# A change to a kernel

A Trainium2 kernel in raw Bass. Each change is traced through the code before it is run; then its result is given, and at the end why.

## The inputs

From the reference program:

~~~python
D_MODEL = 1024
BATCH = 1
SEQ = 256
DEPTH = 2
GRID_W = 64
CTX_LEN = 256
N_MIXERS = 2
EPS = 1e-6
MLA_HEADS = 16
Q_LORA = 512
KV_LORA = 256
QK_NOPE = 64
QK_ROPE = 32
V_HEAD = 64
ROPE_THETA = 10000.0
Q_BLOCK = 128
SSD_EXPAND = 2
SSD_INNER = SSD_EXPAND * D_MODEL
SSD_HEADDIM = 64
SSD_HEADS = SSD_INNER // SSD_HEADDIM
SSD_GROUPS = 4
SSD_STATE = 128
SSD_CONV = 5
SSD_CONV_DIM = SSD_INNER + 2 * SSD_GROUPS * SSD_STATE
SSD_IN_DIM = SSD_INNER + SSD_CONV_DIM + 2 * SSD_HEADS
CHUNK = 128
FFN_HIDDEN = ((8 * D_MODEL // 3 + 255) // 256) * 256
kernel_name = "hybrid_mla_ssd_diffusion_block"
_drawn_inputs = setup_inputs
def setup_inputs(seed: int = 0) -> dict:
    key = jax.random.key(seed)
    ks = jax.random.split(key, 32)
    NA = (DEPTH + 1) // 2
    NB = DEPTH // 2
    f32 = jnp.float32
    nrm = lambda k, shape, s: jax.random.normal(k, shape, f32) * s
    gain = lambda k, shape: 1.0 + 0.02 * jax.random.normal(k, shape, f32)
    dt0 = jnp.exp(jax.random.uniform(ks[22], (NB, 2, SSD_HEADS), f32, math.log(1e-3), math.log(1e-1)))
    return {
        "x": nrm(ks[0], (BATCH, SEQ, D_MODEL), 1.0),
        "c": nrm(ks[1], (BATCH, D_MODEL), 1.0),
        "ctx": nrm(ks[2], (BATCH, CTX_LEN, D_MODEL), 1.0),
        "c_ctx": nrm(ks[3], (D_MODEL,), 1.0),
        "ada_w": nrm(ks[4], (DEPTH, D_MODEL, 6 * D_MODEL), D_MODEL ** -0.5),
        "ada_b": nrm(ks[5], (DEPTH, 6 * D_MODEL), 0.02),
        "norm_mix": gain(ks[6], (DEPTH, D_MODEL)),
        "norm_ffn": gain(ks[7], (DEPTH, D_MODEL)),
        "ffn_w1": nrm(ks[8], (DEPTH, D_MODEL, FFN_HIDDEN), D_MODEL ** -0.5),
        "ffn_w3": nrm(ks[9], (DEPTH, D_MODEL, FFN_HIDDEN), D_MODEL ** -0.5),
        "ffn_w2": nrm(ks[10], (DEPTH, FFN_HIDDEN, D_MODEL), FFN_HIDDEN ** -0.5),
        "mla_w_in": nrm(ks[11], (NA, D_MODEL, Q_LORA + KV_LORA + QK_ROPE), D_MODEL ** -0.5),
        "mla_q_norm": gain(ks[12], (NA, Q_LORA)),
        "mla_w_uq": nrm(ks[13], (NA, Q_LORA, MLA_HEADS * (QK_NOPE + QK_ROPE)), Q_LORA ** -0.5),
        "mla_kv_norm": gain(ks[14], (NA, KV_LORA)),
        "mla_w_ukv": nrm(ks[15], (NA, KV_LORA, MLA_HEADS * (QK_NOPE + V_HEAD)), KV_LORA ** -0.5),
        "mla_w_o": nrm(ks[16], (NA, MLA_HEADS * V_HEAD, D_MODEL), (MLA_HEADS * V_HEAD) ** -0.5),
        "ssd_w_in": nrm(ks[17], (NB, D_MODEL, SSD_IN_DIM), D_MODEL ** -0.5),
        "ssd_conv_w": nrm(ks[18], (NB, SSD_CONV, SSD_CONV_DIM), SSD_CONV ** -0.5),
        "ssd_conv_b": nrm(ks[19], (NB, SSD_CONV_DIM), 0.02),
        "ssd_dt_bias": dt0 + jnp.log(-jnp.expm1(-dt0)),
        "ssd_a_log": jnp.log(jax.random.uniform(ks[20], (NB, 2, SSD_HEADS), f32, 1.0, 16.0)),
        "ssd_d": gain(ks[21], (NB, SSD_HEADS)),
        "ssd_norm": gain(ks[23], (NB, SSD_INNER)),
        "ssd_w_o": nrm(ks[24], (NB, SSD_INNER, D_MODEL), SSD_INNER ** -0.5),
        "final_norm": gain(ks[25], (D_MODEL,)),
    }
def setup_inputs(seed=0):
    import zlib
    import numpy as np
    out = dict(_drawn_inputs(seed))
    spreads = {}
    factors = {'norm_mix': 4.543,
     'norm_ffn': 2.882,
     'mla_q_norm': 8.0,
     'mla_kv_norm': 8.0,
     'ssd_conv_b': 25.156,
     'ssd_d': 64.0,
     'ssd_norm': 36.174,
     'final_norm': 8.308}
    for name, (base, spread) in spreads.items():
        noise = np.random.default_rng([zlib.crc32(name.encode()), seed]).standard_normal(out[name].shape)
        drawn = base * np.exp(spread * noise) if base else spread * noise
        out[name] = __import__('jax').numpy.asarray(drawn.astype(out[name].dtype))
    for name, factor in factors.items():
        out[name] = (out[name] * factor).astype(out[name].dtype)
    return out
~~~

## The kernel

This version passes the check below. Parts that the changes do not touch are left out, as marked.

~~~python
import numpy as np
D = 1024
CTX = 256
LAT = 256
TOK = CTX + LAT
KD = D // 128
HEADS = 16
ROPE = 32
QKD = 96
KQ = 512 // 128
KKV = 256 // 128
HID = 2816
KH = HID // 128
SH = 32
GH = 8
GROUPS = 4
GW = GH * 64
INNER = 2048
KI = INNER // 128
# ... lines 20 to 30 left out
A0 = 0
# ... lines 32 to 38 left out
BC = G0 + 3 * KD + 4
# ... lines 40 to 43 left out
F1 = SO + 2 * KD
G1 = F1 + 2 * KH
NBLK = G1 + 3 * KD
RING = 4
PT_BANK = (5, 6, 2)
def g0(m):
    return G0 + 3 * m + 2 * min(m, 2)
# ... lines 51 to 54 left out
        cols[n], cols[n + 1] = 512, 128
    cols[DT] = 512
    return cols
COLS = block_cols()
NORM_K = [8, 2, 4, 8, 8, 16, 8, 8]
NB = [sum(NORM_K[:w]) for w in range(len(NORM_K) + 1)]
NORM_BANK = [6, 7, 6, 6, 6, 6, 6, 6]
STATE_TILES = (((0, 0), (1, 2), (2, 4)), ((0, 1), (1, 3), (3, 5)))
def late(t, k):
    return t >= k if isinstance(t, int) else True
def program(nc, a, out):
    import concourse.bass as bass
# ... lines 67 to 70 left out
    MUL, ADD, SUB = ALU.mult, ALU.add, ALU.subtract
    ds = bass.ds
    with ExitStack() as fixed:
        def sb(name, shape, dt=f32, stack=fixed):
            return stack.enter_context(nc.sbuf_tensor(name, shape, dt))
        def sem(name):
            return fixed.enter_context(nc.semaphore(name))
        X = sb("residual", [128, KD, TOK])
        raw = [sb(f"raw{i}", [128, 1024]) for i in range(RING)]
        wh = [sb(f"w_hi{i}", [128, 1024], f32r) for i in range(RING)]
        wl = [sb(f"w_lo{i}", [128, 1024], f32r) for i in range(RING)]
        T = sb("scratch", [128, 8, 512])
# ... lines 83 to 85 left out
        ones = sb("ones", [128, 128])
# ... lines 87 to 92 left out
        bank = [fixed.enter_context(nc.psum_tensor(f"bank{i}", [128, 512], f32)) for i in range(8)]
# ... lines 94 to 96 left out
            Hmh, Hml = (sb(f"mla_h_{p}", [128, KD, TOK], f32r, ph) for p in ("hi", "lo"))
# ... lines 98 to 100 left out
            cnh, cnl = (sb(f"c_normed_{p}", [128, KQ + KKV, TOK], f32r, ph) for p in ("hi", "lo"))
            qf = sb("q_f32", [128, TOK], f32, ph)
            qh, ql = (sb(f"q_{p}", [128, TOK], f32r, ph) for p in ("hi", "lo"))
            kh, kl = (sb(f"k_{p}", [128, TOK], f32r, ph) for p in ("hi", "lo"))
            vh, vl = (sb(f"v_{p}", [128, 4, 64 * HEADS], f32r, ph) for p in ("hi", "lo"))
            vsh, vsl = (sb(f"v_head_{p}", [128, 2, 4, 64], f32r, ph) for p in ("hi", "lo"))
            P, rtmp = T[:, 5:8, :], T[:, 4, 0:LAT]
            PTh, PTl = (sb(f"probs_t_{p}", [128, 6, 256], f32r, ph) for p in ("hi", "lo"))
            mx, nm, ssum, rs_ = (sb(f"softmax_{p}", [128, 4], f32, ph) for p in ("max", "negmax", "sum", "inv"))
        with ExitStack() as ph:
            H0h, H0l = (sb(f"ffn0_h_{p}", [128, KD, TOK], f32r, ph) for p in ("hi", "lo"))
            U0h, U0l = (sb(f"ffn0_hidden_{p}", [128, KH, TOK], f32r, ph) for p in ("hi", "lo"))
        with ExitStack() as ph:
            xtok = sb("x_tok", [128, 4, INNER], f32, ph)
            Bth, Btl = (sb(f"B_tok_{p}", [128, 4, GROUPS, 128], f32r, ph) for p in ("hi", "lo"))
            CTh, CTl = (sb(f"C_T_{p}", [128, GROUPS, LAT], f32r, ph) for p in ("hi", "lo"))
            zs = sb("z_gate", [128, KI, LAT], f32, ph)
# ... lines 118 to 123 left out
            cbf, cbb = X[:, :, 0:128], X[:, :, 128:256]
            with ExitStack() as ph2:
                H1h, H1l = (sb(f"ssd_h_{p}", [128, KD, TOK], f32r, ph2) for p in ("hi", "lo"))
                up = sb("conv_in", [128, 2, 2, 260], f32, ph2)
                dtw = sb("dt_work", [128, 6, 256], f32, ph2)
                dtT = sb("dt_T", [64, TOK], f32, ph2)
# ... lines 130 to 135 stand in the diff
                E = sb("decay", [128, GH, 128], f32, ph2)
                xgh, xgl = (sb(f"x_group_{p}", [128, 2, GW], f32r, ph2) for p in ("hi", "lo"))
                Y = sb("y_tok", [128, 4, GW], f32, ph2)
                Wh, Wl = (sb(f"W_{p}", [128, GH, 128], f32r, ph2) for p in ("hi", "lo"))
            with ExitStack() as ph2:
                Hyh, Hyl = (sb(f"y_{p}", [128, KI, LAT], f32r, ph2) for p in ("hi", "lo"))
        with ExitStack() as ph:
            H2h, H2l = (sb(f"ffn1_h_{p}", [128, KD, LAT], f32r, ph) for p in ("hi", "lo"))
            U1h, U1l = (sb(f"ffn1_hidden_{p}", [128, KH, LAT], f32r, ph) for p in ("hi", "lo"))
            yout = sb("y_out", [128, KD, LAT], f32, ph)
        raw_loaded = [sem(f"raw_loaded{i}") for i in range(RING)]
        w_hi, w_lo, w_used = sem("w_hi"), sem("w_lo"), sem("w_used")
        par_in, x_in, inputs_in = sem("par_in"), sem("x_in"), sem("inputs_in")
# ... lines 149 to 154 stand in the diff
        q_cp, rope_part, q_rope, q_hi, q_lo = sem("q_copied"), sem("rope_part"), sem("q_roped"), sem("q_hi_"), sem("q_lo_")
        k_hi, k_lo, v_hi, v_lo, v_mm, v_cp = sem("k_hi_"), sem("k_lo_"), sem("v_hi_"), sem("v_lo_"), sem("v_mm"), sem("v_cp")
        dt_cp, dt_tr = sem("dt_copied"), sem("dt_turned")
        s_mm, maxed, nmax, exp_done, rcp, p_norm = (sem(x) for x in ("scores_mm", "maxed", "negmax", "exp_done", "sum_inv", "p_norm"))
        pt_mm, pt_hi, pt_lo, o_mm, o_hi, o_lo = (sem(x) for x in ("pt_mm", "pt_hi", "pt_lo", "o_mm", "o_hi_", "o_lo_"))
        added = sem("added")
        silu_done, hid_f, hid_hi, hid_lo = (sem(x) for x in ("silu_done", "hid_f", "hid_hi", "hid_lo"))
        up_zero, conv_up, conv_init, conv_tap, conv_y, conv_tr, conv_ev, conv_hi, ct_hi, ct_lo = (sem(x) for x in (
            "up_zero", "conv_up", "conv_init", "conv_tap", "conv_y", "conv_tr", "conv_ev", "conv_hi", "ct_hi", "ct_lo"))
        dt_dve, dt_act, cum_mm, cum_exp = (sem(x) for x in ("dt_dve", "dt_act", "cum_mm", "cum_exp"))
        masks_r, dta_hi, w6_done = sem("masks_r_done"), sem("dta_parts"), sem("state_w_done")
        cb_mm, cb_done = sem("cb_mm"), sem("cb_done")
        xs_f, xs_hi, xs_lo, st_mm = (sem(x) for x in ("xs_f", "xs_hi_", "xs_lo_", "states_mm"))
        st_hi, st_dec, st_sum, st_lo, off_mm = (sem(x) for x in ("st_hi", "st_dec", "st_sum", "st_lo", "off_mm"))
        mk_hi, mk_lo, dec_mm, dec_exp, gb, gd, wf, W_hi, W_lo = (sem(x) for x in (
            "masked_hi", "masked_lo", "dec_mm", "dec_exp", "g_backward", "g_done", "w_f32", "W_hi_", "W_lo_"))
        off_rd, y_off = sem("off_read"), sem("y_off_done")
        xg_hi, xg_lo, dg_mm, dx, yx, y_done, yt_mm, yt_done = (sem(x) for x in (
            "xg_hi_", "xg_lo_", "diag_mm", "dx", "y_dx", "y_done", "yt_mm", "yt_done"))
        out_done, stored = sem("out_done"), sem("stored")
        block = fixed.enter_context(nc.Block())
        @block.sync
        def _(sp):
            def load(n, s, dst_cols, src):
                if late(n, RING):
                    sp.wait_ge(w_lo, n - RING + 1)
                sp.dma_start(raw[s % RING][:, 0:dst_cols], src).then_inc(raw_loaded[s % RING], 16)
# ... lines 182 to 192 left out
            sp.dma_start(X[:, :, :], a["xT"]).then_inc(x_in, 16)
# ... lines 194 to 235 left out
            with sp.Fori(0, 2) as i:
                for u in range(4):
                    for r, (k0, k1) in enumerate(K3):
                        load(G1 + 12 * i + 3 * u + r, G1 + 3 * u + r, 128 * (k1 - k0), one("w2", 8 + 4 * i + u)[:, 128 * k0:128 * k1])
            for k in range(KD):
                sp.wait_ge(out_done, k + 1)
                sp.dma_start(out[:, k, :], yout[:, k, :]).then_inc(stored, 16)
            sp.wait_ge(stored, 16 * KD)
        @block.gpsimd
# ... lines 245 to 250 stand in the diff
                    pool.wait_ge(o_mm, i - 1)
                nc.gpsimd.tensor_tensor(P[:, 0, :], P[:, 0, :], rs_[:, 0:1].to_broadcast([128, 512]), MUL).then_inc(p_norm, 1)
                nc.gpsimd.tensor_copy(vsh[:, u, :, :], vh[:, :, ds(64 * i, 64)])
                nc.gpsimd.tensor_copy(vsl[:, u, :, :], vl[:, :, ds(64 * i, 64)]).then_inc(v_cp, 1)
                pool.wait_ge(rcp, 3 * i + 2)
                nc.gpsimd.tensor_tensor(P[:, 1, :], P[:, 1, :], rs_[:, 1:2].to_broadcast([128, 512]), MUL).then_inc(p_norm, 1)
                pool.wait_ge(rcp, 3 * i + 3)
                nc.gpsimd.tensor_tensor(P[:, 2, :].rearrange("p (a k) -> p a k", a=2), P[:, 2, :].rearrange("p (a k) -> p a k", a=2),
                                        rs_[:, 2:4].unsqueeze(2).to_broadcast([128, 2, 256]), MUL).then_inc(p_norm, 1)
            pool.wait_ge(v_lo, 8)
            for i in range(2):
                scale_probs(i, i)
# ... lines 263 to 268 stand in the diff
                nc.gpsimd.memset(up[:, u, :, 0:2], 0.0).then_inc(up_zero, 1)
                nc.gpsimd.memset(up[:, u, :, 258:260], 0.0).then_inc(up_zero, 1)
            def per_head(ap, w):
                return ap.unsqueeze(2).to_broadcast([128, GH, w])
            def weigh_x(e):
                g, d_ = divmod(e, 2)
                for s, (tt, row) in enumerate(STATE_TILES[d_]):
# ... lines 276 to 278 left out
                    nc.gpsimd.tensor_tensor(
                        xsf[s].rearrange("p (h d) -> p h d", d=64),
                        xtok[:, tt, GW * g:GW * g + GW].rearrange("p (h d) -> p h d", d=64),
                        per_head(w6[:, row, GH * g:GH * g + GH], 64), MUL).then_inc(xs_f, 1)
            def mask(m, d_):
# ... lines 284 to 286 left out
                nc.gpsimd.tensor_tensor(mh[:, :, :], tabv(("le", "ge")[d_]).unsqueeze(1).to_broadcast([128, GH, 128]),
                                        per_head(dtAh[:, c, 32 * d_ + GH * g:32 * d_ + GH * g + GH], 128), MUL).then_inc(mk_hi, 1)
            def backward(m):
# ... lines 290 to 292 left out
                nc.gpsimd.tensor_tensor(
                    T[:, 4:6, :].rearrange("p a (h q) -> p (a h) q", q=128),
                    cbb[:, 4 * c + g, :].unsqueeze(1).to_broadcast([128, GH, 128]),
                    per_head(dt[:, 2 + c, 32 + GH * g:32 + GH * g + GH], 128), MUL).then_inc(gb, 1)
            def skip(m):
                g, c = divmod(m, 2)
                if m >= 1:
                    pool.wait_ge(yx, m)
                nc.gpsimd.tensor_tensor(
                    T[:, 7, :].rearrange("p (h d) -> p h d", d=64),
                    xtok[:, 2 + c, GW * g:GW * g + GW].rearrange("p (h d) -> p h d", d=64),
                    per_head(rows[:, 128 + GH * g:128 + GH * g + GH], 64), MUL).then_inc(dx, 1)
# ... lines 305 to 307 left out
                nc.gpsimd.tensor_tensor(y, y, T[:, 7, :], ADD).then_inc(yx, 1)
# ... lines 309 to 324 left out
            for m in range(8):
# ... lines 326 to 328 left out
                    mask(m + 2, 1)
                skip(m)
# ... lines 331 to 336 stand in the diff
            def hi(n, s):
                if isinstance(n, int) and n >= NBLK:
                    return
                act.wait_ge(raw_loaded[s % RING], 4 * (n - s % RING) + 16)
                if late(n, RING):
                    act.wait_ge(w_used, n - RING + 1)
                c = COLS[s]
# ... lines 344 to 351 stand in the diff
                square(w, m, X[:, m, c0:TOK])
            def rms(w, n, dim):
                act.wait_ge(sq_used, NB[w + 1])
                if w >= 1:
                    act.wait_ge(inv, w)
                A(T[:, 4, 0:n], bank[NORM_BANK[w]][:, 0:n], ACT.Sqrt, bias=eps[:, 0:1], scale=1.0 / dim).then_inc(root, 1)
            def his(w, groups, hdst, shift):
                t0 = groups[0][1]
                for k in range(NORM_K[w]):
                    act.wait_ge(nv, NB[w] + k + 1)
                    for g, (m, c0, c1) in enumerate(groups):
                        v = T[:, 2 + k % 2, c0 - t0:c1 - t0]
                        if shift is None:
                            ins = A(hdst(k, c0, c1), v, ACT.Copy)
                        else:
                            ins = A(hdst(k, c0, c1), v, ACT.Identity, bias=shift(k, m))
                    ins.then_inc(nhi, 1)
            act.wait_ge(par_in, 16)
            A(sc[:, :, :], par[:, 0:16].rearrange("p (s k) -> p s k", s=2), ACT.Silu).then_inc(silu_c, 1)
            act.wait_ge(silu_c, 1)
# ... lines 372 to 383 stand in the diff
            rms(0, TOK, D)
            his(0, both, lambda k, c0, c1: Hmh[:, k, c0:c1], lambda k, m: mod[0][:, k, m:m + 1])
            whole = [(0, 0, TOK)]
            for t in range(7):
                act.wait_ge(w_used, IN + t + 1)
                if t == 2:
                    A(kf[64:96, :], bank[0][64:96, :], ACT.Copy).then_inc(proj_out, 1)
                else:
                    c = t if t < 2 else t - 1
                    square(1 if t < 2 else 2, c if t < 2 else c - 2, bank[t % 2][:, :])
                    A(cq[:, c, :], bank[t % 2][:, :], ACT.Copy).then_inc(proj_out, 1)
                hi(IN + t + RING, IN + t + RING)
                if t == 2:
                    act.wait_ge(kr_done, 1)
                    A(kh[64:96, :], kf[64:96, :], ACT.Copy).then_inc(kr_hi, 1)
# ... lines 399 to 401 left out
            for g in range(8):
# ... lines 403 to 408 left out
                A(vh[:, g // 2, 512 * (g % 2):512 * (g % 2) + 512], bank[2 + g % 4][:, :], ACT.Copy).then_inc(v_hi, 1)
# ... lines 410 to 412 left out
            def project(i, n, s, between):
# ... lines 414 to 417 left out
                A(qf[0:QKD, :], bank[0][0:QKD, :], ACT.Copy).then_inc(q_cp, 1)
                act.wait_ge(w_used, n + 2)
                A(kh[0:64, :], bank[1][0:64, :], ACT.Copy).then_inc(k_hi, 1)
                between()
                act.wait_ge(q_rope, i + 1)
                A(qh[0:QKD, :], qf[0:QKD, :], ACT.Copy).then_inc(q_hi, 1)
# ... lines 424 to 503 left out
            def conv(t, n, s, u, kind):
# ... lines 505 to 529 left out
                A(y, acc, ACT.Silu).then_inc(conv_y, 1)
                if kind in "BC":
                    g, dst = t % 4, BTh if kind == "B" else CTh
                    act.wait_ge(conv_y, t + 1)
                    A(dst[:, g, :], T[:, 2 + u, 256:512], ACT.Copy).then_inc(ct_hi, 1)
            for t in range(8):
                conv(t, BC + t, BC + t, t % 2, "BC"[t // 4])
                if 1 <= t <= 4:
                    act.wait_ge(conv_tr, t)
                    A(Bth[:, :, t - 1, :], bank[3 - t % 2][:, :].rearrange("p (t n) -> p t n", n=128), ACT.Copy).then_inc(conv_hi, 1)
            act.wait_ge(w_used, DT + 1)
            A(dtT[:, :], bank[4][0:64, :], ACT.Copy).then_inc(dt_cp, 1)
# ... lines 542 to 544 left out
            A(W[:, 2, :], W[:, 1, :], ACT.Exp, scale=-1.0).then_inc(dt_act, 1)
            A(rows[:, 64:128], rows[:, 64:128], ACT.Exp).then_inc(dt_act, 1)
            act.wait_ge(dt_dve, 3)
            A(W[:, 4, :], W[:, 3, :], ACT.Ln).then_inc(dt_act, 1)
# ... lines 549 to 554 left out
            with act.Fori(0, 4) as i:
                for u in range(4):
                    act.wait_ge(w_used, ZS + 4 * i + u + 1)
                    A(zs[:, ds(4 * i + u, 1), :].rearrange("p o t -> p (o t)"), bank[4 + u % 2][:, 0:LAT], ACT.Silu).then_inc(conv_y, 1)
                    hi(ZS + 4 * i + u + 4, ZS + u + 4)
            act.wait_ge(cum_mm, 1)
            A(et[:, :], bank[6][:, 0:384], ACT.Exp).then_inc(cum_exp, 1)
            def weighed_hi(e):
                for i in range(3 * e, 3 * e + 3):
# ... lines 564 to 566 left out
                    A(xsh[:, i % 3, :], xsf[i % 3], ACT.Copy).then_inc(xs_hi, 1)
            def mask(m, d_):
# ... lines 569 to 571 left out
                for h in range(GH):
                    at = 32 * d_ + GH * g + h
                    last = A(ml[:, h, :], tabv(("le", "ge")[d_]), ACT.Copy, scale=dtAl[:, c, at:at + 1])
                last.then_inc(mk_lo, 1)
            def state_hi(e):
# ... lines 577 to 579 left out
                A(hh[:, 0, :], bank[0][:, :], ACT.Copy).then_inc(st_hi, 1)
            def next_state_hi(e):
                act.wait_ge(st_sum, e + 1)
                A(hh[:, 1, :], T[:, 6, :], ACT.Copy).then_inc(st_hi, 1)
            def exps(m):
# ... lines 585 to 587 left out
                for b in range(2):
                    A(E[:, 4 * b:4 * b + 4, :], bank[6 + b][:, :].rearrange("p (h q) -> p h q", q=128), ACT.Exp).then_inc(dec_exp, 1)
            def weights_hi(m):
                act.wait_ge(wf, m + 1)
# ... lines 592 to 597 stand in the diff
                A(xgh[:, :, :], xtok[:, 2:4, GW * g:GW * g + GW], ACT.Copy).then_inc(xg_hi, 1)
            act.wait_ge(conv_ev, 20)
            mask(0, 0)
# ... lines 601 to 615 left out
            for m in range(8):
# ... lines 617 to 624 left out
                if m in (1, 3, 5):
                    group_x(m // 2 + 1)
                if m < 5:
# ... lines 628 to 637 stand in the diff
            for m in range(8):
                for r in range(2):
                    hi(SO + 2 * m + r + RING, SO + 2 * m + r + RING)
                squares(6, m, 16, CTX)
            rms(6, LAT, D)
            his(6, xlat, lambda k, c0, c1: H2h[:, k, :], lambda k, m: mod[1][:, 24 + k, m:m + 1])
            with act.Fori(0, KH // 2) as i:
                for u in range(2):
                    hidden(2 * i + u, KH + 2 * i + u, u, LAT, U1h, F1 + 4 * i + 2 * u, F1 + 2 * u, 0)
            for m in range(8):
                for r in range(3):
                    hi(G1 + 3 * m + r + RING, G1 + 3 * m + r + RING)
                squares(7, m, 24, CTX)
            rms(7, LAT, D)
        @block.vector
        def _(dve):
            V = nc.vector
            def lo(n, s):
# ... lines 656 to 659 left out
                V.tensor_tensor(wl[s % RING][:, 0:c], raw[s % RING][:, 0:c], wh[s % RING][:, 0:c].bitcast(f32), SUB).then_inc(w_lo, 1)
            def norm(w, src, nk, groups, gn, hdst, ldst, shift):
                b = NB[w]
                t0, t1 = groups[0][1], groups[-1][2]
                dve.wait_ge(root, w + 1)
                V.reciprocal(T[:, 5, 0:t1 - t0], T[:, 4, 0:t1 - t0]).then_inc(inv, 1)
                dve.wait_ge(inv, w + 1)
                def value(k):
                    if k >= 2:
                        dve.wait_ge(nhi, b + k - 1)
                        dve.wait_ge(nlo, b + k - 1)
                    for m, c0, c1 in groups:
                        ins = V.scalar_tensor_tensor(T[:, 2 + k % 2, c0 - t0:c1 - t0], src(k, c0, c1), gn(k, m),
                                                     T[:, 5, c0 - t0:c1 - t0], MUL, MUL)
                    ins.then_inc(nv, 1)
                def low(k):
                    dve.wait_ge(nhi, b + k + 1)
                    for m, c0, c1 in groups:
                        v, h = T[:, 2 + k % 2, c0 - t0:c1 - t0], hdst(k, c0, c1).bitcast(f32)
                        if shift is None:
                            ins = V.tensor_tensor(ldst(k, c0, c1), v, h, SUB)
                        else:
                            ins = V.scalar_tensor_tensor(ldst(k, c0, c1), v, shift(k, m), h, ADD, SUB)
                    ins.then_inc(nlo, 1)
                value(0)
                for k in range(1, nk):
                    value(k)
                    low(k - 1)
                low(nk - 1)
# ... lines 689 to 693 left out
            def ada_out(q, layer, it):
                dve.wait_ge(row_tr, q + 1)
                V.tensor_reduce(mod[layer][:, ds(2 * it, 2), :].rearrange("p t s -> p (t s)"),
                                bank[7][:, 256:264].rearrange("p (m h) -> p m h", h=2), AX.X, ADD).then_inc(mod_ev, 1)
# ... lines 698 to 995 left out
            def undecayed(m):
# ... lines 997 to 1000 left out
                for h in range(GH):
                    q = slice(128 * (h % 4), 128 * (h % 4) + 128)
                    last = V.scalar_tensor_tensor(T[:, 2 + h // 4, q], cbf[:, 4 * c + g, :], dt[:, 2 + c, GH * g + h:GH * g + h + 1],
# ... lines 1004 to 1058 left out
            dve.wait_ge(yt_done, 8)
# ... lines 1060 to 1078 left out
            dve.wait_ge(root, 8)
            V.reciprocal(T[:, 5, 0:LAT], T[:, 4, 0:LAT]).then_inc(inv, 1)
            dve.wait_ge(inv, 8)
            for k in range(KD):
                V.scalar_tensor_tensor(yout[:, k, :], X[:, k, CTX:TOK], par[:, PAR["final"] + k:PAR["final"] + k + 1],
                                       T[:, 5, 0:LAT], MUL, MUL).then_inc(out_done, 1)
        @block.tensor
        def _(pe):
            mm = nc.tensor.matmul
# ... lines 1088 to 1091 left out
            def tile(n, s, o, h, l, k0, nk, first, final, kwait=None, mid=None):
                pe.wait_ge(w_lo, n + 1)
                for k in range(nk):
# ... lines 1095 to 1097 left out
                    last = three(o, wh[s % RING][:, w], wl[s % RING][:, w], h(k0 + k), l(k0 + k),
# ... lines 1099 to 1102 left out
            def ada(n, s, q, acc):
# ... lines 1104 to 1107 left out
                for r in range(2):
                    pe.wait_ge(w_lo, n + r + 1)
                    for k in range(4):
                        lhs = smov[:, 4 * r + k, :, :].rearrange("p s h -> p (s h)")
                        w, sl = slice(256 * k, 256 * k + 256), (s + r) % RING
                        mm(acc[0:4, 0:256], lhs, wh[sl][:, w], start=r + k == 0, stop=False)
                        last = mm(acc[0:4, 0:256], lhs, wl[sl][:, w], start=False, stop=r == 1 and k == 3)
                    last.then_inc(w_used, 1)
            def turn_ready(q):
                pe.wait_ge(row_cp, q + 1)
                if late(q, 1):
                    pe.wait_ge(mod_ev, q)
            def turn(q):
# ... lines 1121 to 1132 stand in the diff
                if q == 1:
                    pe.wait_ge(inputs_in, 32)
                    pe.wait_ge(ones_set, 2)
# ... lines 1136 to 1146 stand in the diff
                if t == 2:
                    pe.wait_ge(mod_ev, 8)
                if t == 4:
                    pe.wait_ge(kr_part, 1)
# ... lines 1151 to 1159 stand in the diff
                if g >= 4:
                    pe.wait_ge(v_lo, g - 3)
                tk, c = slice(128 * (g // 2), 128 * (g // 2) + 128), slice(512 * (g % 2), 512 * (g % 2) + 512)
                for k in range(KKV):
                    sl = (VB + k) % RING
                    last = three(bank[2 + g % 4][:, :], cnh[:, k, tk], cnl[:, k, tk], wh[sl][:, c], wl[sl][:, c], k == 0, k == KKV - 1)
                    if g == 7:
                        last.then_inc(w_used, 1)
# ... lines 1168 to 1174 stand in the diff
                else:
                    pe.wait_ge(nlo, NB[3])
                tile(n, s, bank[0][:, :], lambda k: cnh[:, KKV + k, :], lambda k: cnl[:, KKV + k, :], 0, KQ, True, True).then_inc(w_used, 1)
# ... lines 1178 to 1180 left out
                s1 = (s + 1) % RING
                for k in range(KKV):
                    w = slice(64 * k, 64 * k + 64)
                    last = three(bank[1][0:64, :], wh[s1][:, w], wl[s1][:, w], cnh[:, k, :], cnl[:, k, :], k == 0, k == KKV - 1)
                last.then_inc(w_used, 1)
            def scores(i, p):
# ... lines 1187 to 1189 left out
                if p < 2:
                    q = slice(CTX + 128 * p, CTX + 128 * p + 128)
                    last = three(bank[p][:, :], qh[0:QKD, q], ql[0:QKD, q], kh[0:QKD, :], kl[0:QKD, :], True, True)
                else:
                    if late(i, 1):
                        pe.wait_ge(exp_done, 4 * i)
                    for t in range(2):
                        q = slice(128 * t, 128 * t + 128)
                        last = three(bank[4][:, 256 * t:256 * t + 256], qh[0:QKD, q], ql[0:QKD, q],
                                     kh[0:QKD, 0:CTX], kl[0:QKD, 0:CTX], True, True)
                last.then_inc(s_mm, 1)
            def transpose_probs(i, p):
# ... lines 1202 to 1205 left out
                if p < 2:
                    for k in range(4):
                        last = nc.tensor.transpose(b[:, 128 * k:128 * k + 128], P[:, p, 128 * k:128 * k + 128], tabv("ident"))
                else:
                    for k in range(2):
                        for t in range(2):
                            last = nc.tensor.transpose(b[:, 256 * k + 128 * t:256 * k + 128 * t + 128],
                                                       P[:, 2, 256 * t + 128 * k:256 * t + 128 * k + 128], tabv("ident"))
                last.then_inc(pt_mm, 1)
            def values(i, u):
# ... lines 1216 to 1221 left out
                for k in range(2):
                    last = three(bank[3][0:64, 0:CTX], vsh[:, u, k, :], vsl[:, u, k, :], PTh[:, 4 + k, :], PTl[:, 4 + k, :], k == 0, k == 1)
                last.then_inc(o_mm, 1)
# ... lines 1225 to 1251 left out
            head(15, 1)
            pe.wait_ge(o_lo, HEADS)
            for m in range(8):
# ... lines 1255 to 1263 stand in the diff
                tile(n, s, bank[2 + 2 * u][:, 0:nt], h, l, 0, 8, True, True, kwait).then_inc(w_used, 1)
                if nt == TOK and late(j, 1):
                    turn_ready(23 + j)
                if late(g, 2):
                    pe.wait_ge(hid_f, g - 1)
                mid = (lambda: turn(23 + j)) if nt == TOK and late(j, 1) else None
                tile(n + 1, s + 1, bank[3 + 2 * u][:, 0:nt], h, l, 0, 8, True, True, None, mid).then_inc(w_used, 1)
            h0 = (lambda k: H0h[:, k, :]), (lambda k: H0l[:, k, :])
            for j in range(2):
                ffn(j, j, j % 2, TOK, *h0, F0 + 4 * j, F0 + 4 * j, NB[3] if j == 0 else None)
                ada(F0 + 4 * j + 2, F0 + 4 * j + 2, 24 + j, bank[7])
            with pe.Fori(1, KH // 2) as i:
                for u in range(2):
# ... lines 1277 to 1297 stand in the diff
                c = slice(CTX, TOK) if kind == "C" else slice(0, TOK)
                tile(n, s, bank[u][:, c], lambda k: H1h[:, k, c], lambda k: H1l[:, k, c], 0, 8, True, True, kwait).then_inc(w_used, 1)
            def to_tokens(t, u, r):
# ... lines 1301 to 1303 left out
                for k in range(4):
                    last = nc.tensor.transpose(bank[2 + u][:, 128 * k:128 * k + 128], T[:, 2 + u, 128 * k:128 * k + 128], tabv("ident"))
                last.then_inc(conv_tr, 1)
            for t in range(8):
                conv_tile(t, BC + t, BC + t, t % 2, "BC"[t // 4], NB[4] if t == 0 else None)
# ... lines 1309 to 1311 left out
            for k in range(8):
                w, sl = slice(64 * k, 64 * k + 64), DT % RING
                last = three(bank[4][0:64, :], wh[sl][:, w], wl[sl][:, w], H1h[:, k, :], H1l[:, k, :], k == 0, k == 7)
            last.then_inc(w_used, 1)
            conv_tile(8, XS, XS, 0, "x", None)
            pe.wait_ge(dt_cp, 1)
            for t in range(4):
                last = nc.tensor.transpose(bank[5][:, 64 * t:64 * t + 64], dtT[:, 128 * t:128 * t + 128], tab[0:64, 0:64])
            last.then_inc(dt_tr, 1)
# ... lines 1321 to 1339 left out
            for q, (name, tt, hs, whole) in enumerate(sums):
                o = bank[6][:, SH * q:SH * q + SH]
                last = mm(o, tabv(name) if name else ones[:, :], dtA[:, tt, hs], start=True, stop=whole is None)
                if whole is not None:
                    last = mm(o, ones[:, :], dtA[:, whole, hs], start=False, stop=True)
            last.then_inc(cum_mm, 1)
            pe.wait_ge(ct_lo, 8)
            pe.wait_ge(conv_ev, 20)
            for c in range(2):
                cs = slice(128 * c, 128 * c + 128)
                for g in range(GROUPS):
                    last = three(bank[2 + c][:, 128 * g:128 * g + 128], BTh[:, g, cs], BTl[:, g, cs], CTh[:, g, cs], CTl[:, g, cs], True, True)
                last.then_inc(cb_mm, 1)
            def decay(m, d_):
# ... lines 1354 to 1358 left out
                for b in range(2):
                    for part in (mh, ml):
                        last = mm(bank[6 + b][:, :], maskr[:, d_, :], part[:, 4 * b:4 * b + 4, :].rearrange("p h q -> p (h q)"),
                                  start=d_ == 0 and part is mh, stop=d_ == 1 and part is ml)
                last.then_inc(dec_mm, 1)
# ... lines 1364 to 1381 left out
            def diagonal(m):
                g, c = divmod(m, 2)
                pe.wait_ge(xg_lo, g + 1)
# ... lines 1385 to 1387 left out
                for h in range(GH):
                    xs = slice(64 * h, 64 * h + 64)
                    last = three(bank[4][:, xs], Wh[:, h, :], Wl[:, h, :], xgh[:, c, xs], xgl[:, c, xs], True, True)
                last.then_inc(dg_mm, 1)
            def to_features(m):
                g, c = divmod(m, 2)
                pe.wait_ge(y_done, m + 1)
                if m:
                    pe.wait_ge(yt_done, m)
                for f in range(4):
                    last = nc.tensor.transpose(bank[5][:, 128 * f:128 * f + 128], Y[:, 2 * (g % 2) + c, 128 * f:128 * f + 128], tabv("ident"))
                last.then_inc(yt_mm, 1)
# ... lines 1400 to 1410 left out
            for m in range(8):
# ... lines 1412 to 1415 left out
                if m < 6:
                    decay(m + 2, 1)
# ... lines 1418 to 1433 stand in the diff
            with pe.Fori(1, KH // 2) as i:
                for u in range(2):
# ... lines 1436 to 1443 stand in the diff
def columns(v):
    return v.reshape(-1, 128).T
def swap_halves():
    return np.concatenate([np.arange(8, 16), np.arange(0, 8), np.arange(24, 32), np.arange(16, 24)])
def shape_tables():
# ... lines 1449 to 1453 left out
    tok = np.arange(LAT)
    inv = (10000.0 ** (-np.arange(8, dtype=np.float32) * 2.0 / 16)).astype(np.float32)
    for axis, pos in ((0, tok // GRID_W), (1, tok % GRID_W)):
        ang = (pos.astype(np.float32)[None, :] * inv[:, None]).astype(np.float32)
        for half, sign in ((0, -1.0), (1, 1.0)):
            at = 16 * axis + 8 * half
            t[64 + at:72 + at, TAB["cos"]:TAB["cos"] + LAT] = np.cos(ang)
            t[96 + at:104 + at, TAB["sin"]:TAB["sin"] + LAT] = sign * np.sin(ang)
# ... lines 1462 to 1505 left out
~~~

## The check

Each version is built for the chip and then run in the instruction-level simulator with its race detector on. The run must end, and the outputs must be finite and agree with the reference within bounds. A version can fail by a data race, a semaphore race, a deadlock, NaN or inf, wrong values, a read of memory that it has not written, or a refusal by the build. The simulator fills memory that was never written with NaN and refuses most reads of bytes that still belong to an earlier tile.

## Change 1, to the kernel above

~~~diff
--- before.py
+++ after.py
@@ -130,6 +130,8 @@
                 BTh, BTl = (sb(f"B_T_{p}", [128, GROUPS, LAT], f32r, ph2) for p in ("hi", "lo"))
             with ExitStack() as ph2:
                 xsh, xsl = (sb(f"xs_{p}", [128, 3, GW], f32r, ph2) for p in ("hi", "lo"))
+                def squared(g):
+                    return xtok[:, 2:4, GW * g:GW * g + GW]
                 xsf = (T[:, 0, :], T[:, 1, :], tab[:, TAB["cos"]:NTAB])
                 hh, hl = (sb(f"state_{p}", [128, 2, GW], f32r, ph2) for p in ("hi", "lo"))
                 mh, ml = (sb(f"dtA_mask_{p}", [128, GH, 128], f32r, ph2) for p in ("hi", "lo"))
@@ -149,6 +151,7 @@
         ones_set, silu_c, sc_hi, sc_lo = sem("ones_set"), sem("silu_c_done"), sem("sc_hi"), sem("sc_lo")
         row_cp, row_tr, mod_ev, mod_done = sem("row_copied"), sem("row_turned"), sem("mod_out"), sem("mod_done")
         sq_ready, sq_used, root, inv = sem("sq_ready"), sem("sq_used"), sem("rms_root"), sem("rms_inv")
+        x_sq, x_acc, gate_sq, gate_acc = sem("x_squared"), sem("x_summed"), sem("gate_squared"), sem("gate_summed")
         nv, nhi, nlo = sem("normed"), sem("normed_hi"), sem("normed_lo")
         proj_out = sem("proj_out")
         kr_part, kr_done, kr_hi, kr_lo = sem("kr_part"), sem("kr_done"), sem("kr_hi"), sem("kr_lo")
@@ -245,6 +248,25 @@
         def _(pool):
             nc.gpsimd.memset(ones[:, :], 1.0).then_inc(ones_set, 1)
             nc.gpsimd.memset(eps[:, :], EPS).then_inc(ones_set, 1)
+            pool.wait_ge(x_in, 16)
+            nc.gpsimd.tensor_tensor(T[:, 6, :], X[:, 0, :], X[:, 0, :], MUL).then_inc(x_acc, 1)
+            for k in range(1, KD):
+                if k >= 3:
+                    pool.wait_ge(x_acc, k - 1)
+                nc.gpsimd.tensor_tensor(T[:, k % 2, :], X[:, k, :], X[:, k, :], MUL).then_inc(x_sq, 1)
+                pool.wait_ge(x_sq, k)
+                pool.wait_ge(x_acc, k)
+                nc.gpsimd.tensor_tensor(T[:, 6, :], T[:, 6, :], T[:, k % 2, :], ADD).then_inc(x_acc, 1)
+            def accumulate(w, n):
+                b = NB[w]
+                pool.wait_ge(sq_used, b)
+                for k in range(1, NORM_K[w] - 1):
+                    pool.wait_ge(sq_ready, b + k + 1)
+                    if k > 1:
+                        pool.wait_ge(sq_used, b + k)
+                    before = T[:, b % 2, 0:n] if k == 1 else T[:, 6, 0:n]
+                    nc.gpsimd.tensor_tensor(T[:, 6, 0:n], before, T[:, (b + k) % 2, 0:n], ADD).then_inc(sq_used, 2 if k == 1 else 1)
+            accumulate(2, TOK)
             def scale_probs(i, u):
                 pool.wait_ge(rcp, 3 * i + 1)
                 if late(i, 2):
@@ -263,6 +285,8 @@
             with pool.Fori(1, HEADS // 2) as i:
                 for u in range(2):
                     scale_probs(2 * i + u, u)
+            accumulate(3, TOK)
+            accumulate(4, TOK)
             pool.wait_ge(added, 16)
             pool.wait_ge(w_used, BC)
             for u in range(2):
@@ -331,6 +355,13 @@
                 if m < 5:
                     backward(m + 3)
                     mask(m + 3, 0)
+                if m >= 6:
+                    pool.wait_ge(gate_sq, m - 4)
+                    if m == 7:
+                        pool.wait_ge(gate_acc, 1)
+                    nc.gpsimd.tensor_tensor(squared(0), squared(0), squared(m - 5), ADD).then_inc(gate_acc, 1)
+            accumulate(6, LAT)
+            accumulate(7, LAT)
         @block.scalar
         def _(act):
             A = nc.scalar.activation
@@ -344,8 +375,7 @@
                 A(wh[s % RING][:, 0:c], raw[s % RING][:, 0:c], ACT.Copy).then_inc(w_hi, 1)
             def square(w, k, src):
                 m = NB[w] + k
-                if m >= 2:
-                    act.wait_ge(sq_used, m - 1)
+                act.wait_ge(sq_used, m - 1)
                 A(T[:, m % 2, 0:src.shape[-1]], src, ACT.Square).then_inc(sq_ready, 1)
             def squares(w, m, q0, c0):
                 act.wait_ge(added, q0 + m + 1)
@@ -372,12 +402,8 @@
             A(smov[:, :, :, 0], sc[:, :, :].rearrange("p s k -> p k s"), ACT.Copy).then_inc(sc_hi, 1)
             for n in range(RING):
                 hi(n, n)
-            for t in range(8):
+            for t in range(16):
                 hi(A0 + t + RING, A0 + t + RING)
-            act.wait_ge(x_in, 16)
-            for t in range(8, 16):
-                hi(A0 + t + RING, A0 + t + RING)
-                square(0, t - 8, X[:, t - 8, :])
             act.wait_ge(inputs_in, 32)
             act.wait_ge(ones_set, 2)
             both = [(1, 0, CTX), (0, CTX, TOK)]
@@ -592,6 +618,11 @@
                 if m >= 1:
                     act.wait_ge(dg_mm, m)
                 A(Wh[:, :, :], E[:, :, :], ACT.Copy).then_inc(W_hi, 1)
+            def square_gated(g):
+                act.wait_ge(yt_done, 2 * g + 2)
+                act.wait_ge(yx, 2 * g + 2)
+                act.wait_ge(xg_lo, g + 1)
+                A(squared(g), zs[:, 4 * g:4 * g + 4, :].rearrange("p (a f) t -> p a (f t)", a=2), ACT.Square).then_inc(gate_sq, 1)
             def group_x(g):
                 if g:
                     act.wait_ge(dg_mm, 2 * g)
@@ -628,10 +659,10 @@
                     mask(m + 3, 0)
                 if m < 6:
                     exps(m + 2)
-            act.wait_ge(yt_done, 8)
+                if m in (2, 4, 6):
+                    square_gated(m // 2 - 1)
+            square_gated(3)
             lat = [(0, 0, LAT)]
-            for k in range(KI):
-                square(5, k, zs[:, k, :])
             rms(5, LAT, INNER)
             his(5, lat, lambda k, c0, c1: Hyh[:, k, :], None)
             xlat = [(0, CTX, TOK)]
@@ -1121,12 +1152,13 @@
                 for t in range(2):
                     last = nc.tensor.transpose(bank[7][:, 256 + 4 * t:260 + 4 * t], mrow[0:4, 128 * t:128 * t + 128], tab[0:4, 0:4])
                 last.then_inc(row_tr, 1)
-            def norm(w, k, n):
-                if k == 0 and w >= 1:
-                    pe.wait_ge(root, w)
-                m = NB[w] + k
-                pe.wait_ge(sq_ready, m + 1)
-                mm(bank[NORM_BANK[w]][:, 0:n], ones[:, :], T[:, m % 2, 0:n], start=k == 0, stop=k == NORM_K[w] - 1).then_inc(sq_used, 1)
+            def norm_sum(w, n):
+                b, K = NB[w], NORM_K[w]
+                pe.wait_ge(root, w)
+                pe.wait_ge(sq_used, b + K - 1)
+                mm(bank[NORM_BANK[w]][:, 0:n], ones[:, :], T[:, 6, 0:n], start=True, stop=False)
+                pe.wait_ge(sq_ready, b + K)
+                mm(bank[NORM_BANK[w]][:, 0:n], ones[:, :], T[:, (b + K - 1) % 2, 0:n], start=False, stop=True).then_inc(sq_used, 1)
             pe.wait_ge(sc_lo, 1)
             for q in range(8):
                 ada(A0 + 2 * q, A0 + 2 * q, q, bank[4 + q % 2])
@@ -1136,11 +1168,10 @@
                 if q >= 1:
                     turn_ready(q - 1)
                     turn(q - 1)
-                if q >= 4:
-                    norm(0, 2 * q - 8, TOK)
-                    norm(0, 2 * q - 7, TOK)
             turn_ready(7)
             turn(7)
+            pe.wait_ge(x_acc, KD)
+            mm(bank[6][:, :], ones[:, :], T[:, 6, :], start=True, stop=True).then_inc(sq_used, KD)
             for t in range(7):
                 if t >= 2:
                     pe.wait_ge(proj_out, t - 1)
@@ -1151,9 +1182,10 @@
                 tile(IN + t, IN + t, bank[t % 2][:, :], lambda k: Hmh[:, k, :], lambda k: Hml[:, k, :], 0, 8,
                      True, True, NB[0] if t == 0 else None).then_inc(w_used, 1)
                 if t in (1, 2):
-                    norm(1, t - 1, TOK)
-                if t >= 4:
-                    norm(2, t - 4, TOK)
+                    if t == 1:
+                        pe.wait_ge(root, 1)
+                    pe.wait_ge(sq_ready, NB[1] + t)
+                    mm(bank[7][:, :], ones[:, :], T[:, (NB[1] + t - 1) % 2, :], start=t == 1, stop=t == 2).then_inc(sq_used, 1)
             pe.wait_ge(w_lo, VB + 2)
             pe.wait_ge(nlo, NB[2])
             for g in range(8):
@@ -1168,7 +1200,7 @@
                 if g < 7:
                     last.then_inc(v_mm, 1)
                 if g == 0:
-                    norm(2, 3, TOK)
+                    norm_sum(2, TOK)
             def project(i, n, s):
                 if late(i, 1):
                     pe.wait_ge(exp_done, 4 * i - 3)
@@ -1255,9 +1287,7 @@
                 if m >= 2:
                     pe.wait_ge(added, m - 1)
                 tile(WO + m, WO + m, bank[m % 2][:, :], lambda k: Oh[:, k, :], lambda k: Ol[:, k, :], 0, 8, True, True).then_inc(w_used, 1)
-                if m:
-                    norm(3, m - 1, TOK)
-            norm(3, 7, TOK)
+            norm_sum(3, TOK)
             def ffn(j, g, u, nt, h, l, n, s, kwait):
                 if late(g, 2):
                     pe.wait_ge(silu_done, g - 1)
@@ -1277,21 +1307,19 @@
                     n, s = F0 + 8 * i + 4 * u, F0 + 4 * u
                     ffn(2 * i + u, 2 * i + u, u, TOK, *h0, n, s, None)
                     ada(n + 2, s + 2, 24 + 2 * i + u, bank[7])
-            def w2(q0, m, n, nt, h, l, w):
+            def w2(q0, m, n, nt, h, l):
                 pe.wait_ge(added, q0 + m - 1)
                 for r, (k0, nk) in enumerate(((0, 8), (8, 8), (16, KH - 16))):
                     tile(n + r, n + r, bank[m % 2][:, 0:nt], h, l, k0, nk, r == 0, r == 2).then_inc(w_used, 1)
-                    if r == 0 and m:
-                        norm(w, m - 1, nt)
                     if r == 1 and nt == TOK and m < 3:
                         turn_ready(45 + m)
                         turn(45 + m)
             pe.wait_ge(hid_lo, KH)
             for m in range(8):
-                w2(8, m, g0(m), TOK, lambda k: U0h[:, k, :], lambda k: U0l[:, k, :], 4)
+                w2(8, m, g0(m), TOK, lambda k: U0h[:, k, :], lambda k: U0l[:, k, :])
                 if m < 2:
                     ada(g0(m) + 3, g0(m) + 3, 46 + m, bank[7])
-            norm(4, 7, TOK)
+            norm_sum(4, TOK)
             def conv_tile(t, n, s, u, kind, kwait):
                 if late(t, 2):
                     pe.wait_ge(conv_up, t - 1)
@@ -1418,16 +1446,21 @@
                 to_features(m)
                 if m < 6:
                     carried(m + 2)
-            for k in range(KI):
-                norm(5, k, LAT)
+            pe.wait_ge(root, 5)
+            pe.wait_ge(gate_acc, 2)
+            for g in (0, 3):
+                if g:
+                    pe.wait_ge(gate_sq, GROUPS)
+                for f in range(4):
+                    last = mm(bank[6][:, 0:LAT], ones[:, :], squared(g)[:, f // 2, 256 * (f % 2):256 * (f % 2) + 256],
+                              start=g + f == 0, stop=g + f == 6)
+            last.then_inc(sq_used, KI)
             for m in range(8):
                 pe.wait_ge(added, 15 + m)
                 for r in range(2):
                     tile(SO + 2 * m + r, SO + 2 * m + r, bank[m % 2][:, 0:LAT], lambda k: Hyh[:, k, :], lambda k: Hyl[:, k, :],
                          8 * r, 8, r == 0, r == 1, NB[5] if m == 0 else None).then_inc(w_used, 1)
-                if m:
-                    norm(6, m - 1, LAT)
-            norm(6, 7, LAT)
+            norm_sum(6, LAT)
             h2 = (lambda k: H2h[:, k, :]), (lambda k: H2l[:, k, :])
             for j in range(2):
                 ffn(j, KH + j, j, LAT, *h2, F1 + 2 * j, F1 + 2 * j, NB[6] if j == 0 else None)
@@ -1436,8 +1469,8 @@
                     ffn(2 * i + u, KH + 2 * i + u, u, LAT, *h2, F1 + 4 * i + 2 * u, F1 + 2 * u, None)
             pe.wait_ge(hid_lo, 2 * KH)
             for m in range(8):
-                w2(24, m, G1 + 3 * m, LAT, lambda k: U1h[:, k, :], lambda k: U1l[:, k, :], 7)
-            norm(7, 7, LAT)
+                w2(24, m, G1 + 3 * m, LAT, lambda k: U1h[:, k, :], lambda k: U1l[:, k, :])
+            norm_sum(7, LAT)
 def tiles(w, cols=128):
     k, m = w.shape
     return np.ascontiguousarray(w.reshape(k // 128, 128, m // cols, cols).transpose(2, 1, 0, 3).reshape(m // cols, 128, -1))
~~~

### Trace

1. Hunks in order.
 - `squared(g)`: a view of `xtok[:, 2:4, GW*g : GW*g+GW]`.
 - New semaphores `x_sq, x_acc, gate_sq, gate_acc`.
 - gpsimd: norm 0's squares and sum into `T[:, 6, :]` through `T[:, 0/1, :]`; `accumulate(w, n)` for w = 2, 3, 4, 6, 7, incrementing `sq_used`; gated sums into `squared(0)` at m = 6, 7.
 - scalar: `square` always waits for `sq_used >= m - 1`; the norm 0 squares and the `x_in` wait go; `square_gated(g)` replaces the sixteen `square(5, ...)`.
 - tensor: `norm` becomes `norm_sum`; norm 0 is one matmul to bank 6 with `sq_used` +8; norm 1 is inlined to bank 7; norm 5 is eight matmuls to bank 6 with `sq_used` +16; `w2` loses its `w`.

2. Constants. `NORM_K = [8, 2, 4, 8, 8, 16, 8, 8]` gives `NB = [0, 8, 10, 14, 22, 30, 46, 54, 62]`. No hunk alters either.

3. Norm 0 on gpsimd. The first instruction writes `T[:, 6]` with `x_acc` 1.
 - k=1: writes `T[:, 1]`, `x_sq` 1, waits `x_sq >= 1` and `x_acc >= 1`, adds, `x_acc` 2.
 - k=3: waits `x_acc >= 2`, so the add that read `T[:, 1]` at k=1 has finished before it is rewritten.
 - k=7: waits `x_acc >= 6`, and the add brings `x_acc` to 8.
 The tensor engine's `pe.wait_ge(x_acc, KD)` asks for exactly 8. Inputs are covered by `pool.wait_ge(x_in, 16)`. All operands are SBUF, legal for GpSimd. Lines 83 to 85 are left out.

4. Norm 0 on the tensor engine. `ones` was waited for at q == 1 with `pe.wait_ge(ones_set, 2)`. Bank 6 is not among the ada banks (4 and 5) or the transpose bank (7) shown. The matmul moves `sq_used` from 0 to 8. Then `rms(0)` waits for `sq_used >= NB[1] = 8`, which is met, and `root` becomes 1.

5. Could increments above 1 be refused? Compute engines now add 2, 8 and 16. The Trainium skill lists "compute semaphores by 1" among its key constraints; whether the builder enforces that is not shown. This remains a small risk of refusal.

6. Norm 1, count of `sq_used`. In the projection loop at t=0 the scalar engine calls `square(1, 0, bank[0])`, so m=8 and it waits `sq_used >= 7`; the value is 8, so it runs. The write to `T[:, 0]` follows the gpsimd reads through `x_acc` and `sq_used`. This ordering is sound.

7. Norm 1, count of `sq_ready`. Question: who raises `sq_ready` for norm 0 now? The printed increment is in `square`:
 `A(T[:, m % 2, ...], src, ACT.Square).then_inc(sq_ready, 1)`.
 In the old code the removed line `square(0, t - 8, X[:, t - 8, :])` ran for eight trips and brought `sq_ready` to 8. The old `norm` then waited for `sq_ready >= m + 1`, that is 9 and 10 in norm 1. That numbering agreed with one increment per square.
 The replacement on gpsimd increments `x_sq` and `x_acc`. The matmul increments `sq_used` by `KD`. Neither touches `sq_ready`, and no other added line increments it. So `sq_ready` is 0 when norm 1 starts.

8. Following the wait. At t=1 the tensor engine issues its tile, increments `w_used`, then does
 `pe.wait_ge(root, 1)` (met by step 4) and `pe.wait_ge(sq_ready, NB[1] + t)`, which is 8 + 1 = 9.
 The scalar engine gives +1 at t=0 (value 1). At t=1 it waits `w_used >= IN + 2`, met by the t=1 tile, waits `sq_used >= 8`, met, and gives +1 (value 2).
 At t=2 it waits `w_used >= IN + 3`. That comes from the tensor engine's t=2 tile, which stands behind the wait for 9.
 So the tensor engine waits for a ninth square, and the scalar engine waits for the tensor engine, with `sq_ready` at 2.

9. Could an unseen increment close it? The hidden lines are unchanged. In the passing version norm 0's eight squares and the norm 1 squares account for 9 and 10 exactly. An additional hidden increment of 8 would have made the old waits vacuous, so nothing printed supports one. The gpsimd queue cannot help either: after norm 0 it enters `accumulate(2, TOK)`, whose first wait is `sq_used >= NB[2] = 10`, reached only after both norm 1 matmuls.

10. `accumulate` on its own numbering, w=2, b=10.
 - k=1: waits `sq_ready >= 12`, adds slots 0 and 1 into `T[:, 6]`, `sq_used` 12.
 - k=2: waits `sq_ready >= 13` and `sq_used >= 12`, then 13.
 `norm_sum` waits 13, then `sq_ready >= 14`, and makes `sq_used` 14. The scheme is consistent with `NB`, but only if `sq_ready` carries the absolute count, so it is short by 8 as well.

11. Norm 5 repeats the omission. `square_gated` increments `gate_sq`, and the last matmul raises `sq_used` by 16, but `sq_ready` gets nothing for those sixteen slots. From norm 6 the shortfall would be 24 against `sq_ready >= 48` at k=1 and 54 in `norm_sum(6)`.

12. Gated sums. At m=6 gpsimd waits `gate_sq >= 2` and adds `squared(1)` into `squared(0)`; at m=7 it waits 3 and `gate_acc >= 1`, and adds `squared(2)`. The tensor engine waits `gate_acc >= 2`, reads g=0, then waits `gate_sq >= 4` and reads g=3. `start` is true only at g=0, f=0, and `stop` at 3 + 3 = 6 only for g=3, f=3. The counts fit. The view is `[128, 2, 512]`, equal in size to four 256-column z blocks.

13. `T[:, 6]` against attention. `P[:, 1, :]` is the same bytes. Later `s_mm` increments come from the tensor engine after `norm_sum(2)`. The Trainium skill's TensorE page says matmuls complete in program order, so the exponentials follow that read.

14. Ranking. The stalled wait of step 8 is certain on every schedule and is met early, in the second tile of the input projection. The increments of step 5 are only a possible refusal. No race was found before that point in the printed lines. The forecast is a hang: `sq_ready` stops at 2 while the tensor engine waits for 9.

Verdict before the run: it deadlocks (chance of passing: 4 in 100).

### Result

The version deadlocked.

~~~text
DeadlockException: Deadlock detected!
simulate(): machine quiescent with 11 timeline(s) still parked — deadlock:
  Core 0: ACT waits for PE, PE waits for ACT.
  The program has branches, so an instruction said to be still to come may never run.
  Core 0: ACT is stuck at I-1054 (Activation, kernel.py:416): w_used (Sem106) is 18 and must be >= 19. PE I-5323 (Matmult, kernel.py:1122) would add 1, but comes 25 instructions after I-5296, where PE is stuck; 151 more instructions would add to it.
  Core 0: PE is stuck at I-5296 (Matmult, kernel.py:1188): sq_ready (Sem118) is 2 and must be >= 9. ACT I-1062 (Activation, kernel.py:379) would add 1, but comes 5 instructions after I-1054, where ACT is stuck; 35 more instructions would add to it.
  Core 0: DVE is stuck at I-2998 (TensorTensor, kernel.py:691): w_hi (Sem104) is 22 and must be >= 23. ACT I-1057 (Activation, kernel.py:375) would add 1, but comes 2 instructions after I-1054, where ACT is stuck; 143 more instructions would add to it.
  Core 0: PL is stuck at I-646 (EventSemaphore, just before kernel.py:268): sq_used (Sem119) is 8 and must be >= 10. PE I-5296 (Matmult, kernel.py:1188) would add 1, but PE is stuck at it; 33 more instructions would add to it.
  Core 0: SP is stuck at I-105 (DMACopy, kernel.py:184): w_lo (Sem105) is 22 and must be >= 23. DVE I-2998 (TensorTensor, kernel.py:691) would add 1, b
~~~

## Trying a fix

Steps 7 and 8 already found this fault: PE is parked at kernel.py:1188 with sq_ready 2 of 9, ACT at line 416 with w_used 18 of 19. Step 11's gated sum has the same slip. A repair can put 8 and 16 missing counts back into sq_ready.

~~~diff
--- before.py
+++ after.py
@@ -152,5 +152,5 @@
         row_cp, row_tr, mod_ev, mod_done = sem("row_copied"), sem("row_turned"), sem("mod_out"), sem("mod_done")
         sq_ready, sq_used, root, inv = sem("sq_ready"), sem("sq_used"), sem("rms_root"), sem("rms_inv")
-        x_sq, x_acc, gate_sq, gate_acc = sem("x_squared"), sem("x_summed"), sem("gate_squared"), sem("gate_summed")
+        x_sq, gate_acc = sem("x_squared"), sem("gate_summed")
         nv, nhi, nlo = sem("normed"), sem("normed_hi"), sem("normed_lo")
         proj_out = sem("proj_out")
@@ -250,12 +250,12 @@
             nc.gpsimd.memset(eps[:, :], EPS).then_inc(ones_set, 1)
             pool.wait_ge(x_in, 16)
-            nc.gpsimd.tensor_tensor(T[:, 6, :], X[:, 0, :], X[:, 0, :], MUL).then_inc(x_acc, 1)
+            nc.gpsimd.tensor_tensor(T[:, 6, :], X[:, 0, :], X[:, 0, :], MUL).then_inc(sq_ready, 1)
             for k in range(1, KD):
                 if k >= 3:
-                    pool.wait_ge(x_acc, k - 1)
+                    pool.wait_ge(sq_ready, k - 1)
                 nc.gpsimd.tensor_tensor(T[:, k % 2, :], X[:, k, :], X[:, k, :], MUL).then_inc(x_sq, 1)
                 pool.wait_ge(x_sq, k)
-                pool.wait_ge(x_acc, k)
-                nc.gpsimd.tensor_tensor(T[:, 6, :], T[:, 6, :], T[:, k % 2, :], ADD).then_inc(x_acc, 1)
+                pool.wait_ge(sq_ready, k)
+                nc.gpsimd.tensor_tensor(T[:, 6, :], T[:, 6, :], T[:, k % 2, :], ADD).then_inc(sq_ready, 1)
             def accumulate(w, n):
                 b = NB[w]
@@ -357,5 +357,5 @@
                     mask(m + 3, 0)
                 if m >= 6:
-                    pool.wait_ge(gate_sq, m - 4)
+                    pool.wait_ge(sq_ready, NB[5] + 4 * (m - 4))
                     if m == 7:
                         pool.wait_ge(gate_acc, 1)
@@ -623,5 +623,5 @@
                 act.wait_ge(yx, 2 * g + 2)
                 act.wait_ge(xg_lo, g + 1)
-                A(squared(g), zs[:, 4 * g:4 * g + 4, :].rearrange("p (a f) t -> p a (f t)", a=2), ACT.Square).then_inc(gate_sq, 1)
+                A(squared(g), zs[:, 4 * g:4 * g + 4, :].rearrange("p (a f) t -> p a (f t)", a=2), ACT.Square).then_inc(sq_ready, 4)
             def group_x(g):
                 if g:
@@ -1171,5 +1171,5 @@
             turn_ready(7)
             turn(7)
-            pe.wait_ge(x_acc, KD)
+            pe.wait_ge(sq_ready, KD)
             mm(bank[6][:, :], ones[:, :], T[:, 6, :], start=True, stop=True).then_inc(sq_used, KD)
             for t in range(7):
@@ -1451,5 +1451,5 @@
             for g in (0, 3):
                 if g:
-                    pe.wait_ge(gate_sq, GROUPS)
+                    pe.wait_ge(sq_ready, NB[6])
                 for f in range(4):
                     last = mm(bank[6][:, 0:LAT], ones[:, :], squared(g)[:, f // 2, 256 * (f % 2):256 * (f % 2) + 256],
~~~

The eight former x_acc increments bring sq_ready to NB[1] = 8, and four gated squares add 4 each, from 30 to 46. ACT's first square follows the norm 0 matmul through sq_used, so increments from the two engines stay ordered. Later waits for 9 and 48 then have their counts. Remaining risks are left-out users of T[:, 6] or xtok, and races that the hang hid. Printed orders fit, so passing is more likely than not. Chance of passing: 76 in 100.

The patched version passed the check.

The run confirms the recount: the simulation ends with no race reported and values within bounds; the patched version was not run on a chip. The patch cures the fault. Each replaced wait asks for the same work as before, so it adds no order and keeps the gpsimd sums and the eight-matmul norm 5. It gives up only the separate counters `x_acc` and `gate_sq`. The run did not test the norm 0 and norm 5 hunks apart.

## Why change 1 failed

The rule comes from the code: a wait for an absolute count can be met only if the increments that can come before it add up to that count. Before the change each square raised `sq_ready` by one in the order of `NB`, which kept the waits reachable. A chip would hang too (not run); the Trainium skill's page on debugging hangs lists unsatisfiable semaphore waits as a cause.

The trace in hindsight. The forecast was right, for the right cause. Steps 7 and 8 decided it, and step 9's Pool wait is confirmed as well.

Step 5's doubt is settled for the build: the program with adds of 2, 8 and 16 was built and simulated. Step 11's second shortage was not reached by the first run; the patched version removes it with the adds of 4 in `square_gated`. Step 3 left lines 83 to 85 open, and step 9 rests partly on left-out lines; the passing run shows no fault from either.

To carry over. When work that raised a counting semaphore comes to raise another one, on the same engine or a different one, list every later wait that uses the old absolute count and recompute it against the increments that remain.
